# A change to a kernel

A Trainium2 kernel in Tile. Each change is traced through the code before it is run; then its result is given, and at the end why.

## The inputs

From the reference program:

~~~python
D_MODEL = 2048
BATCH = 1
SEQ = 256
DEPTH = 1
CTX_LEN = 256
GRID_W = 64
D_CONV = D_MODEL // 2
CONV_WIDTH = 31
CONV_PAD = (CONV_WIDTH - 1) // 2
D_HGRN = D_MODEL // 2
HGRN_HEAD_DIM = 128
HGRN_HEADS = D_HGRN // HGRN_HEAD_DIM
HGRN_CHUNK = 64
D_FF = 4 * D_MODEL
N_MOD = 6
EPS = 1e-6
D_IN = 5 * D_HGRN + 2 * D_CONV + 2 * D_MODEL
kernel_name = 'hybrid_conformer_hgrn2_diffusion_block'
_drawn_inputs = setup_inputs
def setup_inputs(seed: int = 0) -> dict:
    key = jax.random.key(seed)
    ks = jax.random.split(key, 24)
    f32 = jnp.float32
    def nrm(k, shape, scale):
        return jax.random.normal(k, shape, f32) * scale
    def gain(k, shape):
        return 1.0 + 0.05 * jax.random.normal(k, shape, f32)
    return {
        'x': nrm(ks[0], (BATCH, SEQ, D_MODEL), 1.0),
        'c': nrm(ks[1], (BATCH, D_MODEL), 1.0),
        'ctx': nrm(ks[2], (BATCH, CTX_LEN, D_MODEL), 1.0),
        'c_ctx': nrm(ks[3], (D_MODEL,), 1.0),
        'w_mod': nrm(ks[4], (DEPTH, D_MODEL, N_MOD * D_MODEL), 0.5 * D_MODEL ** -0.5),
        'b_mod': nrm(ks[5], (DEPTH, N_MOD * D_MODEL), 0.02),
        'norm_pre_mix': gain(ks[6], (DEPTH, D_MODEL)),
        'norm_post_mix': gain(ks[7], (DEPTH, D_MODEL)),
        'norm_pre_mlp': gain(ks[8], (DEPTH, D_MODEL)),
        'norm_post_mlp': gain(ks[9], (DEPTH, D_MODEL)),
        'w_in': nrm(ks[10], (DEPTH, D_MODEL, D_IN), D_MODEL ** -0.5),
        'conv_dw_w': nrm(ks[11], (DEPTH, CONV_WIDTH, D_CONV), CONV_WIDTH ** -0.5),
        'conv_dw_b': nrm(ks[12], (DEPTH, D_CONV), 0.02),
        'conv_ln_g': gain(ks[13], (DEPTH, D_CONV)),
        'conv_ln_b': nrm(ks[14], (DEPTH, D_CONV), 0.02),
        'conv_pw_w': nrm(ks[15], (DEPTH, D_CONV, D_MODEL), D_CONV ** -0.5),
        'hgrn_lb_logits': nrm(ks[16], (2, DEPTH + 1, D_HGRN), 0.5),
        'hgrn_norm_g': gain(ks[17], (DEPTH, D_HGRN)),
        'hgrn_out_w': nrm(ks[18], (DEPTH, D_HGRN, D_MODEL), D_HGRN ** -0.5),
        'w_out': nrm(ks[19], (DEPTH, D_MODEL, D_MODEL), D_MODEL ** -0.5),
        'mlp_w1': nrm(ks[20], (DEPTH, D_MODEL, D_FF), D_MODEL ** -0.5),
        'mlp_w2': nrm(ks[21], (DEPTH, D_FF, D_MODEL), D_FF ** -0.5),
    }
def setup_inputs(seed=0):
    import zlib
    import numpy as np
    out = dict(_drawn_inputs(seed))
    spreads = {}
    factors = {'ctx': 5.557,
     'c_ctx': 6.981,
     'norm_pre_mix': 3.022,
     'norm_post_mix': 3.584,
     'norm_pre_mlp': 3.554,
     'norm_post_mlp': 3.82,
     'conv_dw_b': 20.792,
     'conv_ln_g': 23.655,
     'conv_ln_b': 61.48,
     'hgrn_lb_logits': 6.371,
     'hgrn_norm_g': 5.442}
    for name, (base, spread) in spreads.items():
        noise = np.random.default_rng([zlib.crc32(name.encode()), seed]).standard_normal(out[name].shape)
        drawn = base * np.exp(spread * noise) if base else spread * noise
        out[name] = __import__('jax').numpy.asarray(drawn.astype(out[name].dtype))
    for name, factor in factors.items():
        out[name] = (out[name] * factor).astype(out[name].dtype)
    return out
~~~

## The kernel

This version passes the check below.

~~~python
import collections
from contextlib import ExitStack
import numpy as np
import concourse.bass as bass
import concourse.tile as tile
from concourse import mybir
F32 = mybir.dt.float32
F32R = mybir.dt.float32r
I32 = mybir.dt.int32
U8 = mybir.dt.uint8
AF = mybir.ActivationFunctionType
ALU = mybir.AluOpType
P = 128
T = 256
D = 2048
KT = D // P
DH = 1024
NH = 8
CW = 31
PAD = 15
GW = 64
ROWS = T // GW
EPS = 1e-6
TW = 1024
PAGE = 1032
NPAGE = 29
AHEAD = 3
PB = 4
LIVE = 3
_PACK = [("c", 16), ("cc", 16), ("bmod", 96), ("g_pm", 16), ("g_pl", 16),
         ("dww", 8 * CW), ("dwb", 8), ("lng", 8), ("lnb", 8), ("lbl", 32), ("hng", 8), ("ident", 128), ("sel", 2)]
_OFF = {}
_o = 0
for _n, _w in _PACK:
    _OFF[_n] = (_o, _w)
    _o += _w
NPACK = _o
LEVELS = (1, 2, 4, 8, 16, 32, 64)
class Stream:
    def __init__(self, kn):
        self.kn = kn
        self.items = []
        self.done = 0
        self.ready = collections.deque()
    def add(self, ap, paged=False):
        self.items.append((ap, None, paged))
    def add_gemv(self, ap, fn):
        self.items.append((ap, fn, False))
    def prepare(self):
        ap, fn, paged = self.items[self.done]
        self.done += 1
        kn = self.kn
        nc = kn.nc
        raw = kn.wp.tile([P, TW], F32, name="raw", tag="raw", bufs=5)
        nc.sync.dma_start(raw, ap)
        if fn is not None:
            fn(raw)
            return
        if paged:
            hi, lo = (kn.page(F32R, "wpage")[:, :TW] for i in range(2))
        else:
            hi = kn.wp.tile([P, TW], F32R, name="whi", tag="whi", bufs=AHEAD)
            lo = kn.wp.tile([P, TW], F32R, name="wlo", tag="wlo", bufs=AHEAD)
        nc.scalar.activation(out=hi, in_=raw, func=AF.Copy)
        kn.los.append(nc.vector.tensor_tensor(lo, raw, hi.bitcast(F32), op=ALU.subtract))
        self.ready.append((hi, lo))
    def next(self):
        while len(self.ready) < AHEAD and self.done < len(self.items):
            self.prepare()
        while self.done < len(self.items) and self.items[self.done][1] is not None:
            self.prepare()
        return self.ready.popleft()
class Kernel:
    def __init__(self, ctx, tc, a, out):
        self.tc = tc
        self.nc = tc.nc
        self.a = a
        self.out = out
        self.wp = ctx.enter_context(tc.tile_pool(name="wp", bufs=1))
        self.pg = ctx.enter_context(tc.tile_pool(name="pg", bufs=1))
        self.sp = ctx.enter_context(tc.tile_pool(name="sp", bufs=1))
        self.cp = ctx.enter_context(tc.tile_pool(name="cp", bufs=1))
        self.ps = ctx.enter_context(tc.tile_pool(name="ps", bufs=1, space=bass.MemoryType.PSUM))
        self.bg = collections.deque()
        self.los = []
        self.credit = 0.0
    def push(self, gen):
        self.bg.append(gen)
        return gen
    def pump(self, us):
        self.credit = max(self.credit, min(self.credit + us, 3.0))
        for gen in list(self.bg)[:LIVE]:
            while self.credit > 0:
                try:
                    with self.tc.issue_after(self.los[-2].ins):
                        cost = next(gen)
                except StopIteration:
                    self.bg.remove(gen)
                    break
                if cost is None:
                    break
                self.credit -= cost
    def finish(self, gen):
        while gen in self.bg:
            self.credit = 100.0
            self.pump(0.0)
        self.credit = 0.0
    def page(self, dt, name):
        return self.pg.tile([P, PAGE], dt, name=name, tag="page", bufs=NPAGE)
    def bank(self):
        return self.ps.tile([P, 512], F32, name="bank", tag="bank", bufs=8)
    def small(self, n, name):
        if n <= T:
            return self.sp.tile([P, T], F32, name=name, tag="t1", bufs=8)[:, :n]
        if n <= 512:
            return self.sp.tile([P, 512], F32, name=name, tag="t2", bufs=8)[:, :n]
        return self.page(F32, name)[:, :n]
    def at(self, pages, b, n=1):
        return pages[b // PB][:, (b % PB) * T:(b % PB + n) * T]
    def pages(self, n, dt, name):
        return [self.page(dt, f"{name}{j}") for j in range(n)]
    def split(self, src, hi, lo):
        self.nc.scalar.activation(out=hi, in_=src, func=AF.Copy)
        self.nc.vector.tensor_tensor(lo, src, hi.bitcast(F32), op=ALU.subtract)
    def mm3(self, out, w, x, first, last):
        nc = self.nc
        nc.tensor.matmul(out, w[0], x[0], start=first, stop=False)
        nc.tensor.matmul(out, w[0], x[1], start=False, stop=False)
        nc.tensor.matmul(out, w[1], x[0], start=False, stop=last)
    def mm3r(self, out, x, w, first, last):
        nc = self.nc
        nc.tensor.matmul(out, x[0], w[0], start=first, stop=False)
        nc.tensor.matmul(out, x[0], w[1], start=False, stop=False)
        nc.tensor.matmul(out, x[1], w[0], start=False, stop=last)
    def blocks(self, n, x, nk, evac, us, group=2, first=0):
        for b0 in range(first, first + n, group):
            acc = self.bank()
            for j in range(group):
                o = acc[:, j * T:(j + 1) * T]
                for h in range(nk // 8):
                    hi, lo = self.stream.next()
                    for k8 in range(8):
                        k = 8 * h + k8
                        s = slice(k8 * P, (k8 + 1) * P)
                        self.mm3(o, (hi[:, s], lo[:, s]), x(k), k == 0, k == nk - 1)
                    if h < nk // 8 - 1 or j < group - 1:
                        self.pump(us)
            evac(b0, acc)
            self.pump(us)
    def rows(self, x, nk, evac, us):
        accs = [self.bank() for _ in range(4)]
        for k in range(nk):
            hi, lo = self.stream.next()
            for b in range(8):
                s = slice(b * P, (b + 1) * P)
                self.mm3(accs[b // 2][:, (b % 2) * T:(b % 2 + 1) * T], (hi[:, s], lo[:, s]), x(k), k == 0 and b % 2 == 0, k == nk - 1 and b % 2 == 1)
            if k < nk - 1:
                self.pump(us)
        for j in range(4):
            evac(2 * j, accs[j])
        self.pump(us)
    def tokens(self, x, evac, us):
        nc = self.nc
        for g in range(2):
            accs = [self.bank() for _ in range(4)]
            for k in range(KT):
                hi, lo = self.stream.next()
                xh, xl = x(k)
                for tb in range(2):
                    ts_ = slice(tb * P, (tb + 1) * P)
                    for j in range(2):
                        self.mm3r(accs[2 * tb + j], (xh[:, ts_], xl[:, ts_]), (hi[:, j * 512:(j + 1) * 512], lo[:, j * 512:(j + 1) * 512]), k == 0, k == KT - 1)
                if k < KT - 1:
                    self.pump(us)
            for tb in range(2):
                for j in range(2):
                    evac(tb, 2 * g + j, accs[2 * tb + j])
            self.pump(us)
    def cut(self, pages, tb, c):
        return pages[2 * tb + c // 2][:, (c % 2) * 512:(c % 2 + 1) * 512]
    def squares(self, out, src):
        junk = self.small(512, "junk")
        self.nc.scalar.activation(out=junk, in_=src, func=AF.Square, accum_out=out)
    def rstd_tok(self, parts):
        r = self.cp.tile([P, 2], F32, name="rtok", tag="rtok", bufs=4)
        self.nc.vector.tensor_reduce(r, parts.rearrange("p (t n) -> p t n", t=2), axis=mybir.AxisListType.X, op=ALU.add)
        self.rstd(r, r, 1.0 / D)
        return r
    def rstd(self, ms, out, scale):
        nc = self.nc
        nc.scalar.activation(out=out, in_=ms, func=AF.Sqrt, scale=scale, bias=self.eps)
        nc.vector.reciprocal(out=out, in_=out)
    def run(self):
        nc, a = self.nc, self.a
        pack = self.cp.tile([P, NPACK], F32, name="pack")
        nc.sync.dma_start(pack, a["pack"])
        self.v = {n: pack[:, o:o + w] for n, (o, w) in _OFF.items()}
        v = self.v
        self.ones = self.cp.tile([P, P], F32, name="ones")
        nc.vector.memset(self.ones, 1.0)
        self.ones_r = self.cp.tile([P, P], F32R, name="ones_r")
        nc.scalar.copy(out=self.ones_r, in_=self.ones)
        self.grow, self.grow_gen = {}, {}
        self.mean = self.cp.tile([P, P], F32, name="mean")
        nc.vector.memset(self.mean, 1.0 / DH)
        self.eps = self.cp.tile([P, 1], F32, name="eps")
        nc.vector.memset(self.eps, EPS)
        self.vp = []
        self.modv = self.cp.tile([P, 6 * KT], F32, name="modv")
        cc = pack[:, 0:32]
        sc = self.cp.tile([P, 32], F32, name="silu_c")
        nc.scalar.activation(out=sc, in_=cc, func=AF.Sigmoid)
        nc.vector.tensor_tensor(sc, sc, cc, op=ALU.mult)
        self.sc = sc
        s4 = self.cp.tile([P, KT * 4], F32R, name="s4")
        s4v = s4.rearrange("p (k f) -> p f k", f=4)
        for i in range(2):
            self.split(sc[:, i * 16:(i + 1) * 16], s4v[:, 2 * i, :], s4v[:, 2 * i + 1, :])
        lbl = v["lbl"].rearrange("p (d l h) -> p d l h", d=2, l=2)
        self.lb = self.cp.tile([P, 16], F32, name="lb")
        self.lbm = self.cp.tile([P, 16], F32, name="lbm")
        mx = self.cp.tile([P, 16], F32, name="lb_mx")
        e2 = self.cp.tile([P, 32], F32, name="lb_e")
        e2v = e2.rearrange("p (l d h) -> p l d h", l=2, d=2)
        mxv = mx.rearrange("p (d h) -> p d h", d=2)
        nc.vector.tensor_tensor(mxv, lbl[:, :, 0, :], lbl[:, :, 1, :], op=ALU.max)
        for l in range(2):
            nc.vector.tensor_tensor(e2v[:, l], lbl[:, :, l, :], mxv, op=ALU.subtract)
        nc.scalar.activation(out=e2, in_=e2, func=AF.Exp)
        nc.vector.tensor_tensor(mx, e2[:, 0:16], e2[:, 16:32], op=ALU.add)
        nc.vector.reciprocal(out=mx, in_=mx)
        nc.vector.tensor_tensor(self.lb, e2[:, 0:16], mx, op=ALU.mult)
        nc.vector.tensor_scalar(out=self.lbm, in0=self.lb, scalar1=-1.0, scalar2=1.0, op0=ALU.mult, op1=ALU.add)
        st = self.stream = Stream(self)
        steps = []
        n = 0
        for c in range(4):
            for which in (1, 0):
                for kq in range(8):
                    steps.append((c, which, kq))
                    st.add(a["wm0"][(4 * which + c) * 8 + kq])
                    if kq % 4 == 3 and (c, which, kq) >= (1, 0, 0) and (c, -which, kq) >= (1, -1, 7):
                        steps.append(None)
                        if n % 2 == 0:
                            st.add(a["wi0"][n // 2], paged=True)
                        n += 1
        for j in range((n + 1) // 2, 8):
            st.add(a["wi0"][j])
        gem = [(i, k, h) for i in (1, 2, 0, 3) for h in range(2) for k in range(KT)]
        gq = collections.deque(gem)
        def gemv(n):
            for _ in range(n):
                if gq:
                    i, k, h = gq.popleft()
                    st.add_gemv(a["wm1"][(i * KT + k) * 2 + h], lambda raw, i=i, k=k, h=h: self.gemv(raw, i, k, h))
        def w_in(b):
            for h in range(2):
                st.add(a["wi1"][2 * b + h])
        for j in range(8, 16):
            st.add(a["wi0"][j])
            gemv(1)
        for b in range(16, 24):
            w_in(b)
            gemv(1)
        for h in range(8):
            w_in(h)
            gemv(2)
            w_in(8 + h)
            gemv(2)
        for b in [*range(40, 48), *range(32, 40), *range(24, 32), *range(48, 80)]:
            w_in(b)
            if b % 7 < 2:
                gemv(1)
        for nm in ("who", "wpw"):
            for b in range(16):
                st.add(a[nm][b])
                if b % 2 == 0:
                    gemv(1)
        for b in range(32):
            st.add(a["wo"][b])
            if b % 3 < 2 and len(gq) > 2 * KT:
                gemv(1)
        assert len(gq) == 2 * KT
        def w1(q):
            for b in range(32):
                st.add(a["w1"][q * 32 + b])
                if b % 6 == 5:
                    gemv(1)
        def w2(q):
            for b in range(32):
                st.add(a["w2"][q * 32 + b])
                if b % 6 == 5:
                    gemv(1)
        for q in range(4):
            w1(q)
            w2(q)
        assert not gq
        bc = lambda r, n: r.rearrange("p (o t) -> p o t", o=1).broadcast_to([P, n, T])
        xt = [self.pages(4, F32, "x") for i in range(2)]
        hh, hl = ([self.pages(4, F32R, "h") for i in range(2)] for j in range(2))
        r4 = self.cp.tile([P, 4], F32, name="r4")
        def norms():
            ssq = self.cp.tile([P, 8], F32, name="ssq0")
            junk = self.page(F32, "junk")[:, :TW]
            for n in range(9):
                if n < 8:
                    i, tb, h = n // 4, n // 2 % 2, n % 2
                    nc.sync.dma_start(xt[i][2 * tb + h][:, :TW], a[("x", "ctx")[i]][tb * P:(tb + 1) * P, h * TW:(h + 1) * TW])
                if n:
                    nc.scalar.activation(out=junk, in_=xt[(n - 1) // 4][(n - 1) % 4][:, :TW], func=AF.Square, accum_out=ssq[:, n - 1:n])
                yield
            nc.vector.tensor_reduce(r4, ssq.rearrange("p (t n) -> p t n", n=2), axis=mybir.AxisListType.X, op=ALU.add)
            self.rstd(r4, r4, 1.0 / D)
            yield
        def hx(i):
            return lambda k: (self.at(hh[i], k), self.at(hl[i], k))
        A = self.cp.tile([P, 2 * KT], F32, name="A")
        Av = A.rearrange("p (i k) -> p i k", i=2)
        B = self.cp.tile([P, 2 * KT], F32, name="B")
        Bv = B.rearrange("p (i k) -> p i k", i=2)
        values = self.values(0, hx)
        turn = self.turn(xt, r4, [Av[:, 0], Av[:, 1]], [Bv[:, 0], Bv[:, 1]], hh, hl)
        def modulate(ch, which, ps):
            row = self.small(512, "row")[0:4, :]
            nc.scalar.copy(out=row, in_=ps[0:4, :])
            yield
            pt = self.bank()
            for j in range(4):
                nc.tensor.matmul(pt[:, 2 * j:2 * j + 2], row[:, j * P:(j + 1) * P], v["sel"][0:4, :], start=True, stop=True)
            dst = Av if which else Bv
            ks = slice(4 * ch, 4 * ch + 4)
            bm = v["bmod"][:, which * KT + 4 * ch:which * KT + 4 * ch + 4]
            for i in range(2):
                nc.vector.tensor_tensor(dst[:, i, ks], pt[:, 0:8].rearrange("p (j i) -> p i j", i=2)[:, i], bm, op=ALU.add)
                if which:
                    nc.vector.scalar_tensor_tensor(dst[:, i, ks], dst[:, i, ks], 1.0, v["g_pm"][:, ks], op0=ALU.add, op1=ALU.mult)
            if not which:
                yield
                next(turn)
                yield
                next(turn)
        late = iter(())
        normed = norms()
        for step in steps:
            if step is None:
                next(values)
                continue
            ch, which, kq = step
            if kq == 0:
                ps = self.bank()
            if ch == 0:
                next(normed, None)
            if kq in (1, 3, 5):
                next(late, None)
            hi, lo = st.next()
            for k2 in range(2):
                k = 2 * kq + k2
                s = slice(k2 * 512, (k2 + 1) * 512)
                w = s4[:, 4 * k:4 * k + 4]
                nc.tensor.matmul(ps[0:4, :], w, hi[:, s], start=(k == 0), stop=False)
                nc.tensor.matmul(ps[0:4, :], w, lo[:, s], start=False, stop=(k == KT - 1))
            if kq == 7:
                late = modulate(ch, which, ps)
                next(late)
        next(values)
        for _ in late:
            pass
        masks = self.cp.tile([P, 7 * P], U8, name="masks")
        mi = self.page(I32, "masks_in")[:, :7 * P]
        nc.gpsimd.dma_start(mi, a["masks"])
        nc.vector.tensor_copy(masks, mi)
        self.masks = masks.rearrange("p (l t) -> p l t", l=7)
        hlat = hx(0)
        for _ in values:
            pass
        for _ in self.values(1, hx):
            pass
        self.qp = self.pages(2, F32, "q")
        def ev_q(b, acc):
            sg = self.small(512, "sg")
            nc.scalar.activation(out=sg, in_=acc, func=AF.Sigmoid)
            nc.vector.scalar_tensor_tensor(self.at(self.qp, b, 2), acc, P ** -0.5, sg, op0=ALU.mult, op1=ALU.mult)
        self.blocks(8, hlat, KT, ev_q, 1.2)
        self.on = []
        self.osq = self.cp.tile([P, 2 * NH], F32, name="osq")
        self.ended = 0
        heads = []
        for h in range(NH):
            aL, aC = self.bank(), self.bank()
            for d in range(2):
                for hf in range(2):
                    hi, lo = st.next()
                    for i, o in ((1, aC), (0, aL)):
                        for k8 in range(8):
                            k = 8 * hf + k8
                            s = slice(k8 * P, (k8 + 1) * P)
                            self.mm3(o[:, d * T:(d + 1) * T], (hi[:, s], lo[:, s]), hx(i)(k), k == 0, k == KT - 1)
                        if (d, hf, i) != (1, 1, 0):
                            self.pump(1.95)
            e = self.page(F32, "fg")
            nc.scalar.activation(out=e[:, T:3 * T], in_=aL, func=AF.Sigmoid)
            nc.scalar.activation(out=e[:, :TW].rearrange("p (i t) -> p i t", t=T)[:, 0::3, :], in_=aC.rearrange("p (d t) -> p d t", d=2), func=AF.Sigmoid)
            heads.append(self.push(self.head(h, e, self.vp[h // 4])))
            if h > 2:
                self.finish(heads[h - 3])
            self.pump(1.95)
        cgp = self.pages(2, F32, "cg")
        def ev_cg(b, acc):
            nc.scalar.activation(out=self.at(cgp, b, 2), in_=acc, func=AF.Sigmoid)
        self.blocks(8, hlat, KT, ev_cg, 1.1)
        uh = self.pages(2, F32, "uh")
        uv = self.page(F32, "uv")
        RW = GW + 2 * PAD
        uhv = []
        for u in uh:
            nc.gpsimd.memset(u[:, :2 * ROWS * RW], 0.0)
            uhv += [u[:, j * ROWS * RW:(j + 1) * ROWS * RW].rearrange("p (r w) -> p r w", r=ROWS) for j in range(2)]
        uvv = uv[:, :4 * T].rearrange("p (b t) -> p b t", b=4)
        def ev_cv(b, acc):
            sg = self.at(cgp, b, 2)
            if b < 4:
                for j in range(2):
                    nc.vector.tensor_tensor(uhv[b + j][:, :, PAD:PAD + GW], acc[:, j * T:(j + 1) * T].rearrange("p (r w) -> p r w", r=ROWS),
                                            sg[:, j * T:(j + 1) * T].rearrange("p (r w) -> p r w", r=ROWS), op=ALU.mult)
            else:
                nc.vector.tensor_tensor(uvv[:, b - 4:b - 2, :], acc.rearrange("p (b t) -> p b t", b=2), sg.rearrange("p (b t) -> p b t", b=2), op=ALU.mult)
        self.blocks(8, hlat, KT, ev_cv, 1.1)
        conv = self.push(self.conv(uhv, uvv))
        self.sg = self.pages(2, F32, "silu_g")
        def ev_g(b, acc):
            sg = self.small(512, "sg")
            nc.scalar.activation(out=sg, in_=acc, func=AF.Sigmoid)
            for j in range(2):
                s = slice(j * T, (j + 1) * T)
                nc.vector.scalar_tensor_tensor(self.at(self.sg, b + j), acc[:, s], v["hng"][:, b + j:b + j + 1], sg[:, s], op0=ALU.mult, op1=ALU.mult)
        self.blocks(8, hlat, KT, ev_g, 1.1)
        for j in range(2):
            heads.append(self.push(self.readout(j)))
        gp = [[], []]
        def ev_gate(i):
            def ev(b, acc):
                if b % PB == 0:
                    gp[i].append(self.page(F32, "gate"))
                nc.scalar.activation(out=self.at(gp[i], b, 2), in_=acc, func=AF.Sigmoid)
            return ev
        self.blocks(16, hlat, KT, ev_gate(0), 1.1)
        self.blocks(16, hlat, KT, ev_gate(1), 1.1)
        for g in heads:
            self.finish(g)
        def ev_ho(b, acc):
            y = self.at(gp[1], b, 2)
            nc.vector.tensor_tensor(y, acc, y, op=ALU.mult)
        rx = lambda k: (self.at(self.rh, k), self.at(self.rl, k))
        self.blocks(16, rx, 8, ev_ho, 1.2)
        self.finish(conv)
        zh, zl = self.pages(4, F32R, "zh"), self.pages(4, F32R, "zl")
        def ev_pw(b, acc):
            z, y = self.at(gp[0], b, 2), self.at(gp[1], b, 2)
            nc.vector.tensor_tensor(z, acc, z, op=ALU.mult)
            nc.vector.tensor_tensor(z, z, y, op=ALU.add)
            self.split(z, self.at(zh, b, 2), self.at(zl, b, 2))
        cx = lambda k: (self.at(self.ch, k), self.at(self.cl, k))
        self.blocks(16, cx, 8, ev_pw, 1.2)
        xr = self.pages(4, F32, "xr")
        for j in range(4):
            nc.gpsimd.dma_start(xr[j][:, :TW], a["x"][(j // 2) * P:(j // 2 + 1) * P, (j % 2) * TW:(j % 2 + 1) * TW])
        yp = self.pages(4, F32, "y")
        mv = self.modv.rearrange("p (i k) -> p i k", k=KT)
        ssq = self.cp.tile([P, 8], F32, name="ssq")
        def gain_row(i, c):
            self.finish(self.grow_gen[i, c // 2])
            return self.grow[i, c // 2][:, (c % 2) * 512:(c % 2 + 1) * 512]
        def ev_wo(tb, c, acc):
            self.squares(ssq[:, 4 * tb + c:4 * tb + c + 1], acc)
            nc.vector.tensor_tensor(self.cut(yp, tb, c), acc, gain_row(0, c), op=ALU.mult)
        zx = lambda k: (self.at(zh, k), self.at(zl, k))
        self.tokens(zx, ev_wo, 1.4)
        A2 = self.cp.tile([P, KT], F32, name="A2")
        nc.vector.scalar_tensor_tensor(A2, mv[:, 4], 1.0, v["g_pl"], op0=ALU.add, op1=ALU.mult)
        r = self.rstd_tok(ssq)
        ssq2 = self.cp.tile([P, 8], F32, name="ssq2")
        for tb in range(2):
            for c in range(4):
                x1 = self.cut(xr, tb, c)
                nc.vector.scalar_tensor_tensor(x1, self.cut(yp, tb, c), r[:, tb:tb + 1], x1, op0=ALU.mult, op1=ALU.add)
                self.squares(ssq2[:, 4 * tb + c:4 * tb + c + 1], x1)
        r = self.rstd_tok(ssq2)
        h2h, h2l = self.pages(4, F32R, "h2h"), self.pages(4, F32R, "h2l")
        turn = self.turn([xr], r, [A2], [mv[:, 3]], [h2h], [h2l])
        next(turn)
        next(turn)
        def h2_first(k):
            if k % 2 == 0:
                next(turn, None)
            return h2x(k)
        h2x = lambda k: (self.at(h2h, k), self.at(h2l, k))
        y2 = self.pages(4, F32, "y2")
        hid = {}
        def up(q):
            uh_, ul_ = [], []
            hid[q] = (uh_, ul_)
            def ev(b, acc):
                if b % PB == 0:
                    uh_.append(self.page(F32R, "hidh"))
                    ul_.append(self.page(F32R, "hidl"))
                r = self.small(512, "relu")
                nc.scalar.activation(out=r, in_=acc, func=AF.Relu)
                sq = self.small(512, "rsq")
                nc.scalar.activation(out=sq, in_=r, func=AF.Square)
                self.split(sq, self.at(uh_, b, 2), self.at(ul_, b, 2))
            self.rows(h2x if q else h2_first, KT, ev, 1.4)
            self.blocks(8, h2x, KT, ev, 1.4, first=8)
        def down(q):
            uh_, ul_ = hid[q]
            def ev(tb, c, acc):
                y = self.cut(y2, tb, c)
                if q == 0:
                    nc.scalar.copy(out=y, in_=acc)
                elif q < 3:
                    nc.vector.tensor_tensor(y, acc, y, op=ALU.add)
                else:
                    s = self.small(512, "ysum")
                    nc.vector.tensor_tensor(s, acc, y, op=ALU.add)
                    self.squares(ssq[:, 4 * tb + c:4 * tb + c + 1], s)
                    nc.vector.tensor_tensor(y, s, gain_row(1, c), op=ALU.mult)
            self.tokens(lambda k: (self.at(uh_, k), self.at(ul_, k)), ev, 1.4)
        for q in range(3):
            up(q)
            down(q)
        up(3)
        down(3)
        r = self.rstd_tok(ssq)
        for tb in range(2):
            for c in range(4):
                x1 = self.cut(xr, tb, c)
                nc.vector.scalar_tensor_tensor(x1, self.cut(y2, tb, c), r[:, tb:tb + 1], x1, op0=ALU.mult, op1=ALU.add)
                nc.sync.dma_start(self.out[tb * P:(tb + 1) * P, c * 512:(c + 1) * 512], x1)
    def turn(self, xs, r, A, B, hh, hl):
        nc = self.nc
        dg = self.small(2 * P * len(xs), "diag")
        for j in range(2 * len(xs)):
            nc.vector.tensor_scalar(out=dg[:, j * P:(j + 1) * P], in0=self.v["ident"], scalar1=r[:, j:j + 1], scalar2=None, op0=ALU.mult)
        for k in range(0, KT, 2):
            for i, x in enumerate(xs):
                ps = self.bank()
                for j in range(2):
                    for tb in range(2):
                        o = (k + j) % 8 * P
                        nc.tensor.matmul(ps[:, j * T + tb * P:j * T + (tb + 1) * P], x[2 * tb + k // 8][:, o:o + P], dg[:, (2 * i + tb) * P:(2 * i + tb + 1) * P],
                                         start=True, stop=True)
                t = self.small(512, "turned")
                for j in range(2):
                    nc.scalar.activation(out=t[:, j * T:(j + 1) * T], in_=ps[:, j * T:(j + 1) * T], func=AF.Identity, scale=A[i][:, k + j:k + j + 1], bias=B[i][:, k + j:k + j + 1])
                self.split(t, self.at(hh[i], k, 2), self.at(hl[i], k, 2))
            yield
    def gemv(self, raw, i, k, h):
        nc = self.nc
        if k == 0:
            self.accv = self.page(F32, "gacc")
        acc = self.accv[:, :TW]
        s = self.sc[:, k:k + 1]
        if k == 0:
            nc.vector.tensor_scalar(out=acc, in0=raw, scalar1=s, scalar2=None, op0=ALU.mult)
        else:
            nc.vector.scalar_tensor_tensor(acc, raw, s, acc, op0=ALU.mult, op1=ALU.add)
        if k == KT - 1:
            o = (2 + i) * KT + 8 * h
            if i in (1, 2):
                self.bg.appendleft(self.gathered(acc, o))
            else:
                gen = self.gain_row(acc, i // 3, h)
                self.bg.appendleft(gen)
                self.grow_gen[i // 3, h] = gen
    def gain_row(self, acc, i, h):
        nc = self.nc
        g, b = self.page(F32, "gain")[:, :TW], self.page(F32, "bias")[0:1, :TW]
        nc.gpsimd.dma_start(b, self.a["bgain"][2 * i + h:2 * i + h + 1, :])
        nc.gpsimd.dma_start(g, self.a["gain"][2 * i + h:2 * i + h + 1, :].partition_broadcast(P))
        yield None
        nc.vector.tensor_tensor(acc[0:1, :], acc[0:1, :], b, op=ALU.add)
        parts = []
        for j in range(2):
            parts.append([self.sp.tile([P, 512], F32R, name="gpart", tag="t2", bufs=8) for i in range(2)])
            self.split(acc[:, j * 512:(j + 1) * 512], *parts[j])
            yield 1.2
        yield None
        row = self.grow[i, h] = self.page(F32, "gain_row")[:, :TW]
        for j in range(2):
            ps = self.bank()
            for n, w in enumerate(parts[j]):
                nc.tensor.matmul(ps, self.ones_r, w, start=(n == 0), stop=(n == 1))
            s = slice(j * 512, (j + 1) * 512)
            nc.vector.tensor_tensor(row[:, s], ps, g[:, s], op=ALU.mult)
            yield 0.6
    def gathered(self, acc, o):
        yield None
        nc = self.nc
        ps = self.bank()
        for j in range(8):
            nc.tensor.matmul(ps[:, j:j + 1], acc[:, j * P:(j + 1) * P], self.ones[:, 0:1], start=True, stop=True)
        nc.vector.tensor_tensor(self.modv[:, o:o + 8], ps[:, 0:8], self.v["bmod"][:, o:o + 8], op=ALU.add)
    def values(self, ch, hx):
        nc = self.nc
        accs = [self.bank() for _ in range(4)]
        for kq in range(8):
            hi, lo = self.stream.next()
            for k2 in range(2):
                k = 2 * kq + k2
                s = slice(k2 * 512, (k2 + 1) * 512)
                for i in range(2):
                    xh, xl = hx(i)(k)
                    for tb in range(2):
                        ts_ = slice(tb * P, (tb + 1) * P)
                        o = accs[2 * i + tb]
                        nc.tensor.matmul(o, xh[:, ts_], hi[:, s], start=(k == 0), stop=False)
                        nc.tensor.matmul(o, xh[:, ts_], lo[:, s], start=False, stop=False)
                        nc.tensor.matmul(o, xl[:, ts_], hi[:, s], start=False, stop=(k == KT - 1))
                if k2 == 0:
                    yield
            if kq == 7:
                self.vp.append(self.pages(2, F32, f"v{ch}"))
                for i in range(2):
                    for tb in range(2):
                        nc.scalar.copy(out=self.vp[ch][i][:, tb * 512:(tb + 1) * 512], in_=accs[2 * i + tb])
            yield
    def head(self, h, e, vp):
        nc = self.nc
        ev = e[:, :TW].rearrange("p (i t) -> p i t", t=T)
        for d in range(2):
            s = e[:, 2 * d * T:2 * (d + 1) * T]
            nc.vector.tensor_scalar(out=s, in0=s, scalar1=self.lbm[:, 8 * d + h:8 * d + h + 1], scalar2=self.lb[:, 8 * d + h:8 * d + h + 1],
                                    op0=ALU.mult, op1=ALU.add)
        yield 0.7
        x6 = self.sp.tile([P, 6 * T], F32, name="x6", tag="x6", bufs=2)
        nc.scalar.activation(out=x6[:, 0:2 * T], in_=e[:, 0:2 * T], func=AF.Copy, scale=-1.0, bias=1.0)
        nc.scalar.activation(out=x6[:, 4 * T:6 * T], in_=e[:, 2 * T:4 * T], func=AF.Copy, scale=-1.0, bias=1.0)
        q = self.at(self.qp, h)
        nc.vector.tensor_tensor(x6[:, 2 * T:4 * T].rearrange("p (i t) -> p i t", t=T), ev[:, 2:0:-1, :],
                                q.rearrange("p (o t) -> p o t", o=1).broadcast_to([P, 2, T]), op=ALU.mult)
        ks = self.small(T, "ksum")
        nc.vector.tensor_tensor(ks, x6[:, T:2 * T], x6[:, 4 * T:5 * T], op=ALU.add)
        yield 1.0
        sc = self.small(512, "sc")
        sc4 = sc.rearrange("p (c t) -> p c t", c=4)
        def halves(o, step, n, m):
            return bass.AP(x6.tensor, x6.offset + o, [x6.ap[0], [2 * m, n // (2 * m)], [step + m, 2], [1, m]])
        for n, m in enumerate((0, 1, 2, 4, 8, 16, 32, 64, 128)):
            if 0 < m < 128:
                left = self.small(T, "left")
                nc.scalar.copy(out=left.rearrange("p (n s m) -> p n s m", s=2, m=m), in_=halves(T, 3 * T, T, m))
            yield None
            ps = self.bank()
            for b in range(2):
                if m == 0:
                    w, r = ks[:, b * P:(b + 1) * P], q[:, b * P:(b + 1) * P]
                elif m < 128:
                    w, r = left[:, b * P:(b + 1) * P], halves(2 * T + b * P, T, P, m)
                else:
                    w = x6[:, T:T + P] if b == 0 else x6[:, 4 * T + P:5 * T]
                    r = x6[:, 3 * T + P:4 * T] if b == 0 else x6[:, 2 * T:2 * T + P]
                nc.tensor.matmul(ps[:, b * P:(b + 1) * P], w, r, start=True, stop=True)
            pv = ps[:, :T].rearrange("p (b t) -> p b t", b=2)
            if m == 0:
                nc.scalar.copy(out=sc4[:, 0::3, :], in_=pv)
            elif m == 128:
                nc.scalar.copy(out=sc4[:, 1:3, :], in_=pv)
            else:
                nc.vector.copy_predicated(sc4[:, 0::3, :], self.masks[:, n - 1:n, :].broadcast_to([P, 2, P]), pv)
            if m == 0:
                continue
            lo = x6[:, 0:3 * T].rearrange("p (n w) -> p n w", w=2 * m)[:, :, 0:m]
            hi = x6[:, 3 * T:6 * T].rearrange("p (n w) -> p n w", w=2 * m)[:, :, m:2 * m]
            d = e[:, 0:4 * T].rearrange("p (n w) -> p n w", w=2 * m)
            nb = 3 * T // (2 * m)
            no = T // (2 * m)
            nc.vector.tensor_tensor(lo, lo, d[:, 0:nb, m:m + 1].broadcast_to([P, nb, m]), op=ALU.mult)
            nc.vector.tensor_tensor(hi, hi, d[:, no:no + nb, 0:1].broadcast_to([P, nb, m]), op=ALU.mult)
            if m < 128:
                nc.vector.tensor_tensor(d[:, :, 0:1], d[:, :, 0:1], d[:, :, m:m + 1], op=ALU.mult)
            yield 1.4
        yield None
        pt = self.bank()
        for j, o in enumerate((0, P, 5 * T, 5 * T + P)):
            nc.tensor.transpose(out=pt[:, j * P:(j + 1) * P], in_=x6[:, o:o + P], identity=self.v["ident"])
        kt = self.small(512, "kt")
        nc.scalar.copy(out=kt, in_=pt)
        yield None
        c = (h % 4) * P
        ps = self.bank()
        for d in range(2):
            for tb in range(2):
                nc.tensor.matmul(ps[:, d * P:(d + 1) * P], kt[:, (2 * d + tb) * P:(2 * d + tb + 1) * P],
                                 vp[1][:, tb * 512 + c:tb * 512 + c + P], start=(tb == 0), stop=(tb == 1))
        st = self.small(T, "state")
        nc.scalar.copy(out=st, in_=ps[:, 0:T])
        yield None
        po = self.bank()
        for tb in range(2):
            o = po[:, tb * P:(tb + 1) * P]
            for d in range(2):
                nc.tensor.matmul(o, x6[:, (3 - d) * T + tb * P:(3 - d) * T + (tb + 1) * P], st[:, d * P:(d + 1) * P], start=(d == 0), stop=False)
            for sb in range(2):
                nc.tensor.matmul(o, sc[:, sb * T + tb * P:sb * T + (tb + 1) * P], vp[0][:, sb * 512 + c:sb * 512 + c + P], start=False, stop=(sb == 1))
        if h % PB == 0:
            self.on.append(self.page(F32, "o"))
        o = self.at(self.on, h)
        nc.scalar.copy(out=o, in_=po[:, :T])
        for tb in range(2):
            junk = self.small(P, "junk")
            nc.scalar.activation(out=junk, in_=o[:, tb * P:(tb + 1) * P], func=AF.Square, accum_out=self.osq[:, 2 * h + tb:2 * h + tb + 1])
        self.ended += 1
    def readout(self, j):
        nc = self.nc
        while self.ended < 4 * (j + 1):
            yield None
        r = self.osq[:, 8 * j:8 * j + 8]
        self.rstd(r, r, 1.0 / P)
        if j == 0:
            self.rh, self.rl = self.pages(2, F32R, "rh"), self.pages(2, F32R, "rl")
        for h in range(4 * j, 4 * j + 4):
            o = self.at(self.on, h)
            dg = self.small(T, "diag")
            for tb in range(2):
                nc.vector.tensor_scalar(out=dg[:, tb * P:(tb + 1) * P], in0=self.v["ident"], scalar1=self.osq[:, 2 * h + tb:2 * h + tb + 1], scalar2=None, op0=ALU.mult)
            yield 0.4
            yield None
            ps = self.bank()
            for tb in range(2):
                nc.tensor.matmul(ps[:, tb * P:(tb + 1) * P], o[:, tb * P:(tb + 1) * P], dg[:, tb * P:(tb + 1) * P], start=True, stop=True)
            nc.vector.tensor_tensor(o, ps[:, :T], self.at(self.sg, h), op=ALU.mult)
            self.split(o, self.at(self.rh, h), self.at(self.rl, h))
            yield 0.8
    def conv(self, uhv, uvv):
        nc, v = self.nc, self.v
        y = self.pages(2, F32, "conv")
        dww = v["dww"].rearrange("p (b w) -> p b w", b=8)
        out = lambda b: self.at(y, b).rearrange("p (r w) -> p r w", r=ROWS)
        n = 0
        for w in (PAD, *(w for w in range(CW) if w != PAD)):
            for b in range(4):
                src, c = uhv[b][:, :, w:w + GW], dww[:, b, w:w + 1]
                if w == PAD:
                    nc.vector.tensor_scalar(out=out(b), in0=src, scalar1=c, scalar2=v["dwb"][:, b:b + 1], op0=ALU.mult, op1=ALU.add)
                else:
                    nc.vector.scalar_tensor_tensor(out(b), src, c, out(b), op0=ALU.mult, op1=ALU.add)
                n += 1
                if n % 4 == 0:
                    yield 1.6
        for b in range(4, 8):
            o, u = out(b), uvv[:, b - 4, :].rearrange("p (r w) -> p r w", r=ROWS)
            nc.vector.tensor_scalar(out=o, in0=u, scalar1=dww[:, b, PAD:PAD + 1], scalar2=v["dwb"][:, b:b + 1], op0=ALU.mult, op1=ALU.add)
            for dr in (-3, -2, -1, 1, 2, 3):
                r0, r1 = max(0, -dr), min(ROWS, ROWS - dr)
                nc.vector.scalar_tensor_tensor(o[:, r0:r1], u[:, r0 + dr:r1 + dr], dww[:, b, PAD + dr:PAD + dr + 1], o[:, r0:r1], op0=ALU.mult, op1=ALU.add)
            yield 1.6
        bc = lambda r: r.rearrange("p (o t) -> p o t", o=1).broadcast_to([P, PB, T])
        kt_ = lambda pg: pg[:, :TW].rearrange("p (b t) -> p b t", b=PB)
        def mean(src):
            m = self.bank()
            for j in range(2):
                red = self.small(T, "lnred")
                nc.vector.tensor_reduce(red, kt_(src[j]).rearrange("p b t -> p t b"), axis=mybir.AxisListType.X, op=ALU.add)
                nc.tensor.matmul(m[:, :T], self.mean, red, start=(j == 0), stop=(j == 1))
            return m
        m = mean(y)
        yield 2.2
        mu = self.small(T, "lnmu")
        nc.scalar.copy(out=mu, in_=m[:, :T])
        for j in range(2):
            nc.vector.tensor_tensor(kt_(y[j]), kt_(y[j]), bc(mu), op=ALU.subtract)
        yield 2.2
        sq = self.pages(2, F32, "lnsq")
        for j in range(2):
            nc.scalar.activation(out=sq[j][:, :TW], in_=y[j][:, :TW], func=AF.Square)
        m = mean(sq)
        yield 2.2
        self.rstd(m[:, :T], mu, 1.0)
        for j in range(2):
            nc.vector.tensor_tensor(kt_(y[j]), kt_(y[j]), bc(mu), op=ALU.mult)
        yield 2.2
        for b in range(8):
            o = self.at(y, b)
            nc.vector.tensor_scalar(out=o, in0=o, scalar1=v["lng"][:, b:b + 1], scalar2=v["lnb"][:, b:b + 1], op0=ALU.mult, op1=ALU.add)
        yield 1.6
        self.ch, self.cl = self.pages(2, F32R, "convh"), self.pages(2, F32R, "convl")
        for b in range(0, 8, 2):
            o, e = self.at(y, b, 2), self.at(sq, b, 2)
            nc.scalar.activation(out=e, in_=o, func=AF.Sigmoid)
            nc.vector.tensor_tensor(o, o, e, op=ALU.mult)
            self.split(o, self.at(self.ch, b, 2), self.at(self.cl, b, 2))
            yield 1.2
_IN = [("pack", (P, NPACK), F32), ("x", (T, D), F32), ("ctx", (T, D), F32), ("bgain", (4, TW), F32), ("gain", (4, TW), F32), ("masks", (P, 7 * P), I32),
       ("wm0", (64, P, TW), F32), ("wm1", (128, P, TW), F32), ("wi0", (16, P, TW), F32), ("wi1", (160, P, TW), F32),
       ("wpw", (16, P, TW), F32), ("who", (16, P, TW), F32), ("wo", (32, P, TW), F32), ("w1", (128, P, TW), F32), ("w2", (128, P, TW), F32)]
def _masks():
    i = np.arange(P)
    s, t = i[:, None], i[None, :]
    out = []
    for m in LEVELS:
        out.append((s // (2 * m) == t // (2 * m)) & (s // m != t // m))
    return np.concatenate([o.astype(np.int32) for o in out], axis=1)
def kernel(x, c, ctx, c_ctx, w_mod, b_mod, norm_pre_mix, norm_post_mix, norm_pre_mlp, norm_post_mlp,
           w_in, conv_dw_w, conv_dw_b, conv_ln_g, conv_ln_b, conv_pw_w, hgrn_lb_logits, hgrn_norm_g,
           hgrn_out_w, w_out, mlp_w1, mlp_w2):
    import concourse.bacc as bacc
    from concourse.bass_utils import run_bass_kernel_spmd
    f = lambda v: np.ascontiguousarray(np.asarray(v))
    cols = lambda v: f(v).reshape(-1, P).T
    def cb(w):
        w = f(w)
        kt, n = w.shape[0] // P, w.shape[1] // P
        return w.reshape(kt // 8, 8, P, n, P).transpose(3, 0, 2, 1, 4).reshape(-1, P, TW)
    def rows(w):
        n = w.shape[0] // P
        return w.reshape(n, P, 2, TW).transpose(2, 0, 1, 3).reshape(-1, P, TW)
    def both(w):
        n = w.shape[0] // P
        return np.concatenate([w[:, :TW].reshape(n, P, TW), cb(w[:, TW:])], axis=0)
    def row(w):
        w = f(w)
        return w.reshape(8, 2, P, w.shape[1] // 512, 512).transpose(3, 0, 2, 1, 4).reshape(-1, P, TW)
    sel = np.zeros((P, 2), np.float32)
    sel[0:2, 0] = 1.0
    sel[2:4, 1] = 1.0
    parts = {
        "c": cols(c), "cc": cols(c_ctx), "bmod": cols(b_mod), "g_pm": cols(norm_pre_mix),
        "g_pl": cols(norm_pre_mlp),
        "dww": f(conv_dw_w)[0].reshape(CW, 8, P).transpose(2, 1, 0).reshape(P, 8 * CW),
        "dwb": cols(conv_dw_b), "lng": cols(conv_ln_g), "lnb": cols(conv_ln_b), "lbl": cols(hgrn_lb_logits), "hng": cols(hgrn_norm_g),
        "ident": np.eye(P, dtype=np.float32), "sel": sel,
    }
    wm, wi, w1, w2 = f(w_mod)[0], f(w_in)[0], f(mlp_w1)[0], f(mlp_w2)[0]
    arrays = {
        "pack": np.concatenate([parts[n] for n, _ in _PACK], axis=1),
        "x": f(x)[0],
        "ctx": f(ctx)[0],
        "bgain": np.concatenate([f(b_mod).reshape(-1, TW)[n:n + 2] for n in (4, 10)], axis=0),
        "gain": np.concatenate([f(norm_post_mix).reshape(-1, TW), f(norm_post_mlp).reshape(-1, TW)], axis=0),
        "masks": _masks(),
        "wm0": row(wm[:, :2 * D]),
        "wm1": wm[:, 2 * D:].reshape(KT, P, 4, 2, TW).transpose(2, 0, 3, 1, 4).reshape(-1, P, TW),
        "wi0": row(wi[:, :DH]),
        "wi1": cb(wi[:, DH:]),
        "wpw": cb(f(conv_pw_w)[0]),
        "who": cb(f(hgrn_out_w)[0]),
        "wo": rows(f(w_out)[0]),
        "w1": np.concatenate([both(w1[:, i * D:(i + 1) * D]) for i in range(4)], axis=0),
        "w2": np.concatenate([rows(w2[i * D:(i + 1) * D]) for i in range(4)], axis=0),
    }
    arrays = {k: np.ascontiguousarray(v) for k, v in arrays.items()}
    nc = bacc.Bacc("TRN2", target_bir_lowering=False, num_devices=1)
    a = {n: nc.dram_tensor(n, s, dt, kind="ExternalInput").ap() for n, s, dt in _IN}
    out = nc.dram_tensor("out", (T, D), F32, kind="ExternalOutput").ap()
    with tile.TileContext(nc) as tc, ExitStack() as ctx_:
        Kernel(ctx_, tc, a, out).run()
    r = run_bass_kernel_spmd(nc, [arrays], core_ids=[0])
    o = np.asarray(r.results[0]["out"])
    return o.reshape(1, T, D)
~~~

## The check

Each version is built for the chip and then run in the instruction-level simulator with its race detector on. The run must end, and the outputs must be finite and agree with the reference within bounds. A version can fail by a data race, a semaphore race, a deadlock, NaN or inf, wrong values, a read of memory that it has not written, or a refusal by the build. The simulator fills memory that was never written with NaN and refuses most reads of bytes that still belong to an earlier tile. Tile gives a tile its slot at its first write; tiles of one tag take their slots in the order in which the code first writes them, while other ready work may be reordered; a deadlock over slots is found when the kernel is built. The race detector takes semaphore waits and drains, with what follows from them, as order. Queue order serves between TensorE's matmuls and transposes, except in the row-tile case below; on another engine it does not order a compute instruction's write after an earlier compute instruction's read, whatever the distance. It also counts as data races, when nothing orders them, two engines on one PSUM bank and 32-partition quadrant, reads included; two matmuls from different row tiles of one tiling mode into one bank and quadrant; and two Pool instructions in which different Q7 cores both read or both write the same 16 partitions, the cores being counted from each operand's start partition. A wait on an engine's compute instruction covers its earlier compute instructions. Most reads of SBUF or PSUM bytes last written under another tensor's name are refused, padding included.

## Change 1, to the kernel above

~~~diff
--- before.py
+++ after.py
@@ -27,6 +27,7 @@
 AHEAD = 3
 PB = 4
 LIVE = 3
+STEPS = [(c, t) for c in range(1, 8) for t in (4, 7)]
 _PACK = [("c", 16), ("cc", 16), ("bmod", 96), ("g_pm", 16), ("g_pl", 16),
          ("dww", 8 * CW), ("dwb", 8), ("lng", 8), ("lnb", 8), ("lbl", 32), ("hng", 8), ("ident", 128), ("sel", 2)]
 _OFF = {}
@@ -234,16 +235,15 @@
         st = self.stream = Stream(self)
         steps = []
         n = 0
-        for c in range(4):
-            for which in (1, 0):
-                for kq in range(8):
-                    steps.append((c, which, kq))
-                    st.add(a["wm0"][(4 * which + c) * 8 + kq])
-                    if kq % 4 == 3 and (c, which, kq) >= (1, 0, 0) and (c, -which, kq) >= (1, -1, 7):
-                        steps.append(None)
-                        if n % 2 == 0:
-                            st.add(a["wi0"][n // 2], paged=True)
-                        n += 1
+        for c in range(8):
+            for t in range(8):
+                steps.append((c, t))
+                st.add(a["wm0"][8 * c + t])
+                if (c, t) in STEPS:
+                    steps.append(None)
+                    if n % 2 == 0:
+                        st.add(a["wi0"][n // 2], paged=True)
+                    n += 1
         for j in range((n + 1) // 2, 8):
             st.add(a["wi0"][j])
         gem = [(i, k, h) for i in (1, 2, 0, 3) for h in range(2) for k in range(KT)]
@@ -302,13 +302,15 @@
         def norms():
             ssq = self.cp.tile([P, 8], F32, name="ssq0")
             junk = self.page(F32, "junk")[:, :TW]
-            for n in range(9):
+            for n in range(10):
                 if n < 8:
                     i, tb, h = n // 4, n // 2 % 2, n % 2
                     nc.sync.dma_start(xt[i][2 * tb + h][:, :TW], a[("x", "ctx")[i]][tb * P:(tb + 1) * P, h * TW:(h + 1) * TW])
-                if n:
-                    nc.scalar.activation(out=junk, in_=xt[(n - 1) // 4][(n - 1) % 4][:, :TW], func=AF.Square, accum_out=ssq[:, n - 1:n])
-                yield
+                if n > 1:
+                    m = n - 2
+                    nc.scalar.activation(out=junk, in_=xt[m // 4][m % 4][:, :TW], func=AF.Square, accum_out=ssq[:, m:m + 1])
+                if n % 2:
+                    yield
             nc.vector.tensor_reduce(r4, ssq.rearrange("p (t n) -> p t n", n=2), axis=mybir.AxisListType.X, op=ALU.add)
             self.rstd(r4, r4, 1.0 / D)
             yield
@@ -320,47 +322,44 @@
         Bv = B.rearrange("p (i k) -> p i k", i=2)
         values = self.values(0, hx)
         turn = self.turn(xt, r4, [Av[:, 0], Av[:, 1]], [Bv[:, 0], Bv[:, 1]], hh, hl)
-        def modulate(ch, which, ps):
+        def modulate(c, ps):
             row = self.small(512, "row")[0:4, :]
             nc.scalar.copy(out=row, in_=ps[0:4, :])
             yield
             pt = self.bank()
             for j in range(4):
                 nc.tensor.matmul(pt[:, 2 * j:2 * j + 2], row[:, j * P:(j + 1) * P], v["sel"][0:4, :], start=True, stop=True)
-            dst = Av if which else Bv
-            ks = slice(4 * ch, 4 * ch + 4)
-            bm = v["bmod"][:, which * KT + 4 * ch:which * KT + 4 * ch + 4]
-            for i in range(2):
-                nc.vector.tensor_tensor(dst[:, i, ks], pt[:, 0:8].rearrange("p (j i) -> p i j", i=2)[:, i], bm, op=ALU.add)
-                if which:
-                    nc.vector.scalar_tensor_tensor(dst[:, i, ks], dst[:, i, ks], 1.0, v["g_pm"][:, ks], op0=ALU.add, op1=ALU.mult)
-            if not which:
-                yield
-                next(turn)
-                yield
-                next(turn)
+            ks = slice(2 * c, 2 * c + 2)
+            for n, dst in enumerate((Av, Bv)):
+                bm = v["bmod"][:, (1 - n) * KT + 2 * c:(1 - n) * KT + 2 * c + 2]
+                for i in range(2):
+                    nc.vector.tensor_tensor(dst[:, i, ks], pt[:, 4 * n + i:4 * n + 4:2], bm, op=ALU.add)
+                    if n == 0:
+                        nc.vector.scalar_tensor_tensor(dst[:, i, ks], dst[:, i, ks], 1.0, v["g_pm"][:, ks], op0=ALU.add, op1=ALU.mult)
+            yield
+            next(turn)
         late = iter(())
         normed = norms()
         for step in steps:
             if step is None:
                 next(values)
                 continue
-            ch, which, kq = step
-            if kq == 0:
+            c, t = step
+            if t == 0:
                 ps = self.bank()
-            if ch == 0:
-                next(normed, None)
-            if kq in (1, 3, 5):
+            next(normed, None)
+            if t in (1, 2):
                 next(late, None)
             hi, lo = st.next()
-            for k2 in range(2):
-                k = 2 * kq + k2
-                s = slice(k2 * 512, (k2 + 1) * 512)
+            o = ps[0:4, t // 4 * T:(t // 4 + 1) * T]
+            for k4 in range(4):
+                k = 4 * (t % 4) + k4
+                s = slice(k4 * T, (k4 + 1) * T)
                 w = s4[:, 4 * k:4 * k + 4]
-                nc.tensor.matmul(ps[0:4, :], w, hi[:, s], start=(k == 0), stop=False)
-                nc.tensor.matmul(ps[0:4, :], w, lo[:, s], start=False, stop=(k == KT - 1))
-            if kq == 7:
-                late = modulate(ch, which, ps)
+                nc.tensor.matmul(o, w, hi[:, s], start=(k == 0), stop=False)
+                nc.tensor.matmul(o, w, lo[:, s], start=False, stop=(k == KT - 1))
+            if t == 7:
+                late = modulate(c, ps)
                 next(late)
         next(values)
         for _ in late:
@@ -837,7 +836,7 @@
         "bgain": np.concatenate([f(b_mod).reshape(-1, TW)[n:n + 2] for n in (4, 10)], axis=0),
         "gain": np.concatenate([f(norm_post_mix).reshape(-1, TW), f(norm_post_mlp).reshape(-1, TW)], axis=0),
         "masks": _masks(),
-        "wm0": row(wm[:, :2 * D]),
+        "wm0": wm[:, :2 * D].reshape(4, 4, P, 2, 8, T)[:, :, :, ::-1].transpose(4, 3, 0, 2, 1, 5).reshape(-1, P, TW),
         "wm1": wm[:, 2 * D:].reshape(KT, P, 4, 2, TW).transpose(2, 0, 3, 1, 4).reshape(-1, P, TW),
         "wi0": row(wi[:, :DH]),
         "wi1": cb(wi[:, DH:]),
~~~

### Trace

1. The hunks in order.
 - `STEPS` lists 14 pairs: c=1..7, t=4 and 7.
 - The steps loop becomes 8 chunks of 8 stream items. `wm0` is read at `8*c+t`, and `None` steps and paged `wi0` items are placed by `STEPS`.
 - `norms()` runs 10 trips, with the square two behind the load and a yield on odd n. It touches the `x` pages, `junk` and `ssq0`.
 - `modulate(c, ps)` handles both scale and shift of two blocks. It touches the `t2` row, bank `pt`, `Av` and `Bv`, then makes one `next(turn)`.
 - The step loop makes N=256 matmuls into `ps[0:4, t//4*T:...]`, and advances `late` at t=1 and 2.
 - The host layout of `wm0` changes.

2. Does the `wm0` layout match its use? `wm[:, :2*D]` reshaped `(4, 4, P, 2, 8, T)` has row k=4a+b and column which·2048+c·256+x. `[:, :, :, ::-1]` puts scale first. `transpose(4, 3, 0, 2, 1, 5)` gives (c, w, a, P, b, T), so the array index is 8c+4w+a, 64 in all, each (P, 1024). The kernel takes w=t//4, a=t%4, `k = 4 * (t % 4) + k4`, and columns `k4*T`. First trip: c=0, t=0, k=0..3. Middle: c=3, t=5 is array index 29, w=1, a=1, k=4..7. Last: c=7, t=7 is index 63, k=12..15. It agrees with the `_IN` shape (64, P, TW).

3. Do two accumulation groups in one bank spoil each other? Scale fills columns 0:256 at t=0..3 and ends with k=15. Shift starts at t=4 with `start=(k == 0)`. The PSUM page of the Trainium skill says that a first matmul clears bits over the bank and not data. The scale group is complete by then, so its sums stay. Within the shift group the later matmuls add to columns whose bits were set by its own start. This closes.

4. Is `modulate` indexed rightly? `pt[:, 2j:2j+2]` holds (i=0, i=1) for row block j. Blocks j=0,1 are scale and j=2,3 are shift. `pt[:, 4 * n + i:4 * n + 4:2]` gives for n=0, i=0 columns 0 and 2; for n=0, i=1 columns 1 and 3; for n=1, i=1 columns 5 and 7. The bias columns are `(1 - n) * KT + 2 * c`, so scale takes 16+2c and shift 2c, with `dst` `Av` then `Bv`. VectorE takes one PSUM input per instruction, the other being SBUF. This is legal and right.

5. Is `r4` written before the first `turn`? `norms` yields at n=1, 3, 5, 7, 9, and the sixth `next` does the reduction and `rstd`. `next(normed, None)` is called every step, so this is at c=0, t=5. Squares run m=0..7 for n=2..9, each after load m, which was issued at trip m. The first `next(turn)` is at (1,2). This closes.

6. When does each `turn` run? `late` is made at (c,7) and its first `next` copies the row. At (c+1,1) the second `next` writes `Av`/`Bv` and yields. At (c+1,2) the third does `next(turn)`. So turn number c, which writes blocks 2c and 2c+1 of `hh`/`hl`, runs at (c+1,2). Turn 0 is at (1,2), turn 3 at (4,2), and turn 6 (blocks 12, 13) at (7,2). Turn 7 (blocks 14, 15) has no (8,2). It is left to `for _ in late: pass` after the loop.

7. Which block does each `next(values)` read? `values` yields after k2=0 and again after k2=1, so call m (from 1) multiplies k=m-1. `None` steps follow (1,4), (1,7), (2,4), ..., (7,7). Call 1 reads k=0 at (1,4), after turn 0. Call 2 reads k=1. Call 7 at (4,4) reads k=6, after turn 3. Call 13 at (7,4) reads k=12 and call 14 at (7,7) reads k=13, both after turn 6. Every call within the loop follows its writer.

8. What does the call after the loop read? The unchanged lines are `next(values)` and then `for _ in late:`. Call 15 enters kq=7 with k2=0, so k=14. It issues `nc.tensor.matmul(o, xh[:, ts_], hi[:, s], ...)` with `xh = self.at(hh[i], 14)`, that is page 3, columns 512:768. The only writer of those columns is `self.split(t, self.at(hh[i], k, 2), ...)` in turn 7 at k=14, and that comes in the next statement. At this point page 3 has had only columns 0:512 written, by turn 6.

9. Could the count differ, so that call 15 is harmless? In the earlier version, c=1 gives `None` at (1,1,7), (1,0,3), (1,0,7), and c=2 and 3 give four each: 11. Call 12 after the loop then read k=11, which the turns for `ch` 2 had written, while k=12..15 waited for the last `late`. Now the loop makes 14 calls and the trailing one reads k=14. The read really is ahead of its writer in program order. Tile tracks dependencies in traced order, so the later `split` is held behind these matmuls as a write after a read, and no reordering can rescue it.

10. What does the read meet? The page-3 tiles have a slot, since turn 6 wrote their first halves. Columns 512:768 of the new tiles have had no write. Over the stretch the `page` tag is taken by 8 `x` pages, `junk`, 16 `h` pages and 14 `wpage` halves, 39 tiles against `NPAGE = 29`. If the slot served an earlier `wpage` or `junk`, the bytes still belong to that tile and the read is refused. If the slot is fresh, the bytes were never written and hold NaN. Either way it is a read of unwritten memory.

11. Does the stream order hold? A paged `wi0[n//2]` is added after each even n, giving items 0..6, and `range((n + 1) // 2, 8)` with n=14 adds item 7 unpaged. Call 15 pops item 7. The orders agree.

12. Weighing: layout, PSUM groups, slices, norms and stream order all hold. The certain fault is the matmul for k=14, issued by the trailing `next(values)` before turn 7 writes block 14 of `hh` and `hl`. It is met on every schedule. The forecast is a read of memory not yet written. NaN reaching an output is the secondary form, should the slot be fresh and the read itself not be reported.

Verdict before the run: it reads memory that it has not written, or goes out of bounds (chance of passing: 3 in 100).

### Result

The version read memory that it had not written, or went out of bounds.

~~~text
RuntimeError: Attempt to read data for sbuf tensor h3_112 (id: 29) accessed memory that's potentially conflicting with
  - wpage_537 (line 110, 
~~~

## Trying a fix

Steps 8 and 10 found this. `h3_112` (id 29) is page 3 of `hh` or `hl`; its slot last served `wpage_537`, likely created at line 110, where the message is cut. Block 14 must be written before it is read; draining `late` first supplies that and keeps the chunk schedule.

~~~diff
--- before.py
+++ after.py
@@ -362,7 +362,7 @@
                 late = modulate(c, ps)
                 next(late)
-        next(values)
         for _ in late:
             pass
+        next(values)
         masks = self.cp.tile([P, 7 * P], U8, name="masks")
         mi = self.page(I32, "masks_in")[:, :7 * P]
~~~

The last `late` now writes `Av`, `Bv` and blocks 14 and 15 before call 15 reads block 14, and call 16 finds block 15. No tile is added: near the end 4 `x`, 16 `h`, 2 `wpage` and one `gacc` make 23 of 29 pages, and four banks stay outside the `values` sums. The stream order is unchanged. A hidden fault in the new layout or groups is the remaining, small risk. Chance of passing: 93 in 100.

The patched version passed the check.

The run confirms that draining `late` first clears the refused read. It also passes the new `wm0` layout and the chunk groups as a whole, though no run tested them alone; the patched version was not run on a chip. The patch cures the fault and adds only the order that block 14 needs. It gives up call 15 as traced work between the last row copy and turn 7.

## Why change 1 failed

The rule, from the check's statement: most reads of bytes that still belong to an earlier tile are refused. Before the change the trailing `next(values)` was safe only by its number: it read k=11, which the turns had written by then.

A chip would be harmed too: by the code, the matmul takes leftover weight bytes as activations, and the later `split` cannot correct the sum (not run).

The trace in hindsight. Steps 8 and 10 decided it: call 15 comes ahead of turn 7, and the bytes it reads are not yet its tile's own. Steps 6, 7 and 9 recount correctly. Step 10's 39 `page` tiles leave out the `gacc` page, which the stream's look-ahead writes at (7,7), before call 15, so there are 40; its conclusion does not turn on that. Step 10 left open whether the slot was fresh or had served another tile; the result settles that a `wpage` tile held it. Step 12's secondary form, NaN in an output, did not come about. The patched version keeps all 14 calls in the loop and passes, so the order of the two trailing statements was the fault, not the number of calls in the loop by itself.

To carry over. When the number of interleaved generator steps changes, count the calls of the consumer, including the one after the loop, and check that each block it reads has been written by the producer's calls before it in code order.
